# A change to a kernel

A Trainium2 kernel in raw Bass. Each change is traced through the code before it is run; then its result is given, and at the end why.

## The inputs

From the reference program:

~~~python
D_MODEL = 1024
BATCH = 1
SEQ = 256
DEPTH = 2
N_MIXERS = 2
N_HEADS = 8
HEAD_DIM = D_MODEL // N_HEADS
DIFF_HALF = HEAD_DIM // 2
MOBA_BLOCK = 256
MOBA_TOPK = 3
Q_BLOCK = 128
D_FF = -(-8 * D_MODEL // (3 * 256)) * 256
N_BUCKETS = 32
MAX_EXACT = N_BUCKETS // 2
MAX_DISTANCE = 2048
N_MOBA_LAYERS = (DEPTH + 1) // 2
N_DIFF_LAYERS = DEPTH // 2
RMS_EPS = 1e-6
NEG_INF = -1e30
DEPTH_2 = 1
D_MIX = D_MODEL
D_POOL = D_MIX // 2
D_LRU = D_MIX - D_POOL
POOL_WINDOWS = (2, 4, 8, 16)
N_POOL_GROUPS = len(POOL_WINDOWS)
POOL_GROUP_WIDTH = D_POOL // N_POOL_GROUPS
LRU_HEADS = 8
LRU_BLOCK = D_LRU // LRU_HEADS
CONV_WIDTH = 4
LRU_C = 8.0
D_FF_2 = 4 * D_MODEL
PLE_DIM = 256
D_IN_PROJ = D_POOL + D_LRU + D_LRU
_drawn_inputs = setup_inputs
def setup_inputs(seed=0):
    out = dict(first_inputs(seed))
    for name, value in second_inputs(seed + 1).items():
        if name != "x":
            out[name + "_2"] = value
    return out
def setup_inputs(seed=0):
    import zlib
    import numpy as np
    out = dict(_drawn_inputs(seed))
    spreads = {}
    factors = {'pool_b_2': 8.0,
     'pool_scale_2': 3.873,
     'conv_b_2': 8.0,
     'gate_a_b_2': 64.0,
     'gate_x_b_2': 64.0,
     'norm_ple_g_2': 36.693,
     'b_ple_gate_2': 200.0}
    for name, (base, spread) in spreads.items():
        noise = np.random.default_rng([zlib.crc32(name.encode()), seed]).standard_normal(out[name].shape)
        drawn = base * np.exp(spread * noise) if base else spread * noise
        out[name] = __import__('jax').numpy.asarray(drawn.astype(out[name].dtype))
    for name, factor in factors.items():
        out[name] = (out[name] * factor).astype(out[name].dtype)
    return out
~~~

## The kernel

This version passes the check below. Parts that the changes do not touch are left out, as marked.

~~~python
import math
from contextlib import ExitStack
import numpy as np
import concourse.bass as bass
from concourse import mybir
F32 = mybir.dt.float32
F32R = mybir.dt.float32r
BF16 = mybir.dt.bfloat16
ACT = mybir.ActivationFunctionType
ALU = mybir.AluOpType
AX_X = mybir.AxisListType.X
P = 128
D = 1024
KT = D // P
S = 256
ST = S // P
DEPTH = 2
HEADS = 8
HD = D // HEADS
HALF = HD // 2
D_FF = -(-8 * D // (3 * 256)) * 256
# ... lines 22 to 38 left out
PAIRS = HEADS // 2
FF_CHUNKS = D_FF // 256
UP_CHUNKS = D_FF_2 // 256
PER_LAYER = 3 * PAIRS + KT // 2 + 3 * FF_CHUNKS
ATTN = [l * PER_LAYER for l in range(DEPTH)]
OPROJ = [a + 3 * PAIRS for a in ATTN]
FFN = [o + KT // 2 for o in OPROJ]
# ... lines 46 to 54 left out
MISC = 3
FF_ACC = [4, 5, 6, 7]
OP_ACC = [0, 1, 2, 7]
# ... lines 58 to 63 left out
class Slab:
    def __init__(self, first, stride=0, i=0):
        self.first, self.stride, self.i = first, stride, i
    def __add__(self, k):
        return Slab(self.first + k, self.stride, self.i)
    @property
    def place(self):
        return self.first % RING
    @property
    def turn(self):
        return self.first // RING + (self.stride // RING) * self.i if self.stride else self.first // RING
    def plus(self, k):
        return self.first + k + self.stride * self.i if self.stride else self.first + k
# ... lines 77 to 92 left out
def build(nc, x, c, rel_bias, ada_w, ada_b, norm_g, moba_w_qkv, moba_w_o, diff_w_qkv, diff_w_o, diff_lambda,
# ... lines 94 to 96 left out
    V, A, T, G = nc.vector, nc.scalar, nc.tensor, nc.gpsimd
    ds = bass.ds
    LINE = 3 * P
    line_dram = nc.dram_tensor("bias_line", (HEADS, LINE), F32, kind="Internal").ap()
    with ExitStack() as ctx:
        def sb(name, shape, dt=F32):
            return ctx.enter_context(nc.sbuf_tensor(name, shape, dt))
        def sem(name):
            return ctx.enter_context(nc.semaphore(name))
# ... lines 106 to 110 left out
        xt = sb("xt", [P, KT, S])
        y = sb("y", [P, KT, S])
        sq = sb("sq", [P, 2, 2, S])
        h_hi = sb("h_hi", [P, KT, S], F32R)
        h_lo = sb("h_lo", [P, KT, S], F32R)
        o_hi = sb("o_hi", [P, KT, S], F32R)
        o_lo = sb("o_lo", [P, KT, S], F32R)
        silu_g = sb("silu_g", [P, 2, S])
        hid = sb("hid", [P, 2, S])
        hid_hi = sb("hid_hi", [P, 2, S], F32R)
        hid_lo = sb("hid_lo", [P, 2, S], F32R)
        qkv = sb("qkv", [P, 3, 2, S])
        bias = sb("bias", [P, HEADS, LINE])
        prob = sb("prob", [P, 4, LINE])
        pt = sb("pt", [P, 2, LINE])
# ... lines 126 to 128 left out
        ident = sb("ident", [P, P])
        flip = sb("flip", [P, P])
        ones = sb("ones", [P, P])
# ... lines 132 to 135 left out
        gain = sb("gain", [P, 4 * DEPTH, KT])
        rms = sb("rms", [P, S])
        rstd = sb("rstd", [P, S])
# ... lines 139 to 159 left out
        xb, gate_r, gate_i, a_t, th, mult = (view(n) for n in range(6))
# ... lines 161 to 173 left out
        ps = ctx.enter_context(nc.psum_tensor("ps", [P, 8, 512], F32))
        def acc(banks, t):
            return ps[:, banks[t // 2], (t % 2) * S:(t % 2) * S + S]
        slab_loaded = [sem(f"slab_loaded_{i}") for i in range(RING)]
        slab_hi, slab_lo, slab_done = sem("slab_hi"), sem("slab_lo"), sem("slab_done")
        first_mods = [sem(f"first_mods_{i}") for i in range(6)]
        ada_loaded = [sem(f"ada_loaded_{i}") for i in range(ADA_RING)]
        ada_acc, ada_zero, ada_reduced, mod_ready, gain_ready = (
            sem(n) for n in ("ada_acc", "ada_zero", "ada_reduced", "mod_ready", "gain_ready"))
        c_pair_ready = sem("c_pair_ready")
        rows_loaded, small_loaded, x_loaded = sem("rows_loaded"), sem("small_loaded"), sem("x_loaded")
        rowsA_loaded = sem("rowsA_loaded")
        ident_step, const_ready, diag_zero = sem("ident_step"), sem("const_ready"), sem("diag_zero")
# ... lines 187 to 193 stand in the diff
        acc_done, y_scaled = sem("acc_done"), sem("y_scaled")
# ... lines 195 to 202 stand in the diff
            sem(n) for n in ("silu_ready", "hid_ready", "hid_hi_ready", "hid_lo_ready", "acc_cleared"))
        relu_ready = sem("relu_ready")
        lam_step, lam_exp = sem("lam_step"), sem("lam_exp")
        lruc_exp, lruc_step = sem("lruc_exp"), sem("lruc_step")
        mix_out, conv_step, conv_done, gates_done, gates_out, lru_exp, lru_step, lru_mult, lru_scan = (
            sem(n) for n in ("mix_out", "conv_step", "conv_done", "gates_done", "gates_out", "lru_exp",
                             "lru_step", "lru_mult", "lru_scan"))
        pads_zero, pool_step, pool_done, pool_mm, pool_out, gelu_ready, lru_ready = (
            sem(n) for n in ("pads_zero", "pool_step", "pool_done", "pool_mm", "pool_out", "gelu_ready",
                             "lru_ready"))
        mix_hi, mix_ready = sem("mix_hi"), sem("mix_ready")
        p_turned, p_hi_ready, p_lo_ready = (sem(n) for n in ("p_turned", "p_hi_ready", "p_lo_ready"))
        proj_done, proj_out, gate_out, gate_mixed = (
            sem(n) for n in ("proj_done", "proj_out", "gate_out", "gate_mixed"))
        final_ready, final_turned, final_out, stored = (
            sem(n) for n in ("final_ready", "final_turned", "final_out", "stored"))
        out_act, out_dve, lru_in, inv_ready, rel_loaded, late_loaded = (
            sem(n) for n in ("out_act", "out_dve", "lru_in", "inv_ready", "rel_loaded", "late_loaded"))
        lam_loaded, bias_turned, bias_ready = sem("lam_loaded"), sem("bias_turned"), sem("bias_ready")
        def first_mod_place(m):
# ... lines 223 to 228 stand in the diff
            return w.rearrange("(j k p) n -> p j k n", p=P, k=2)[:, ds(j, 1)].rearrange("p j k n -> p (j k) n")
        w_qkv = [moba_w_qkv[0], diff_w_qkv[0]]
        w_o = [moba_w_o[0], diff_w_o[0]]
        as_cols = lambda t: t.rearrange("p (k n) -> p k n", k=KT)
# ... lines 233 to 237 left out
        def _(sp):
            def load(n, src, by_rows):
                if n.stride or n.first >= RING:
                    sp.wait_ge(slab_lo, n.plus(1 - RING))
                else:
                    sp.wait_ge(ada_acc, 2 * (n.first + 4))
                place = raw[:, n.place]
                sp.dma_start(as_rows(place) if by_rows else as_cols(place), src)\
# ... lines 246 to 249 left out
            def first_mod(m):
# ... lines 251 to 253 left out
                sp.dma_start(buffer, rows(ada_w[0][:, ds(m // 4 * D, D)], m % 4)).then_inc(done, 16)
# ... lines 255 to 272 left out
            for dst, r, n, src in vectors:
                sp.dma_start(dst[r:r + n, :], src).then_inc(rows_loaded, 16)
# ... lines 275 to 303 left out
            for dst, src in late:
                sp.dma_start(dst, src).then_inc(late_loaded, 16)
# ... lines 306 to 325 left out
        def _(pool):
            def load_ada(l, kp, col, place, need):
                pool.wait_ge(ada_acc, need)
                pool.dma_start(ada_raw[:, place], rows(ada_w[l][:, ds(col, D)], kp)).then_inc(ada_loaded[place], 16)
            G.memset(ident[:], 0.0).then_inc(ident_step, 1)
# ... lines 331 to 333 left out
            G.memset(flip[:], 0.0).then_inc(ident_step, 1)
# ... lines 335 to 337 left out
            G.memset(line[:], NEG_INF).then_inc(line_zero, 1)
            pool.wait_ge(line_zero, 1)
            pool.wait_ge(rel_ready, 1)
            for a, b, k in bucket_runs():
                last = G.tensor_copy(line[:, a:b], rel_t[:, k:k + 1].to_broadcast([HEADS, b - a]))
# ... lines 343 to 346 left out
            for first, at, width in ((0, 0, S), (P, S, P)):
                src = bass.AP(line_dram.tensor, first, [[1, P], [LINE, HEADS], [1, width]])
                pool.dma_start(bias[:, :, at:at + width], src).then_inc(bias_loaded, 16)
            for t in range(MAX_WINDOW):
                last = G.memset(inv_t[:, t:t + 1], 1.0 / (t + 1))
            last.then_inc(inv_ready, 1)
# ... lines 353 to 367 stand in the diff
                T.matmul(out_ap, hi_s, hi_m, start=start, stop=False, skip_group_check=True)
                T.matmul(out_ap, hi_s, lo_m, start=False, stop=False, skip_group_check=True)
                return T.matmul(out_ap, lo_s, hi_m, start=False, stop=stop, skip_group_check=True)
            def col_slab(n, h_base=None):
                pe.wait_ge(slab_lo, n.plus(1))
                wh, wl = as_cols(w_hi[:, n.place]), as_cols(w_lo[:, n.place])
                for k in range(KT):
                    if h_base is not None:
                        pe.wait_ge(h_ready, h_base + k + 1)
                    for o in range(2):
                        cs = slice(o * P, o * P + P)
# ... lines 379 to 381 left out
            def v_slab(n):
                pe.wait_ge(slab_lo, n.plus(1))
                wh, wl = as_cols(w_hi[:, n.place]), as_cols(w_lo[:, n.place])
                for k in range(KT):
                    for t in range(ST):
                        ts = slice(t * P, t * P + P)
# ... lines 388 to 394 stand in the diff
                    cs = slice(t * P, t * P + P)
                    for k in range(2):
                        last = three(acc(banks, t), wh[:, k, cs], wl[:, k, cs], hi[:, k], lo[:, k],
# ... lines 398 to 411 stand in the diff
                        last = T.matmul(ps[:, bank, s * KT + t:s * KT + t + 1], ada_sum[:, s, t * P:(t + 1) * P],
                                        ones[:, 0:1], start=True, stop=True)
                last.then_inc(ada_reduced, 1)
            def clear_acc(banks):
                for b in banks:
                    T.matmul(ps[:, b], zeros[:, 0:P], zeros[:], start=True, stop=True, skip_group_check=True)
            pe.wait_ge(ident_step, 2)
            pe.wait_ge(rowsA_loaded, 32)
            T.transpose(ps[:, 0, 0:ROW_C + KT], rowsA[0:ROW_C + KT, :], ident[0:ROW_C + KT, 0:ROW_C + KT])\
                .then_inc(tab_turned, 1)
            pe.wait_ge(rel_loaded, 16)
            T.transpose(ps[0:HEADS, 1, 0:N_BUCKETS], rel_rows[:], ident[0:N_BUCKETS, 0:N_BUCKETS])\
                .then_inc(rel_turned, 1)
            pe.wait_ge(x_loaded, 16)
            for b in range(4):
# ... lines 427 to 431 left out
                last.then_inc(x_turned, 1)
            pe.wait_ge(rows_loaded, 16 * N_VECTORS)
            T.transpose(ps[:, 2, 0:P], rowsB, ident[:]).then_inc(tab_turned, 1)
# ... lines 435 to 444 left out
            pe.wait_ge(x_ready, 4)
            pe.wait_ge(rms_ready, 1)
            pe.wait_ge(tab_ready, 3)
            for b, bank in enumerate(FLIP_BANKS):
                T.matmul(ps[:, bank], flip[:], bias_flat[:, b * 512:(b + 1) * 512], start=True, stop=True)\
# ... lines 450 to 452 left out
            for l in range(DEPTH):
                units = 1 + l
                def turn_probs(pairs):
                    pe.wait_ge(p_ready, pairs)
                    for hh in range(2):
# ... lines 458 to 469 stand in the diff
                        last = T.matmul(ps[:, MISC, hh * S + P:(hh + 1) * S], v[:, 1, hs], pt[:, hh, S:S + P],
                                        start=False, stop=True, skip_group_check=True)
                    last.then_inc(pv_done, 1)
                def head_squares(pairs):
                    pe.wait_ge(head_sq, pairs)
                    T.matmul(ps[:, MISC], ones[:], silu_g[:].rearrange("p a b -> p (a b)"), start=True, stop=True)\
                        .then_inc(head_sum, 1)
                def scores(need):
                    pe.wait_ge(qkv_out, need)
                    q, k = qkv[:, 0], qkv[:, 1]
                    for hh in range(2):
                        for cc in range(units):
                            if l == 0:
                                rs = slice(0, P)
                                late, early = ps[:, 4, hh * S:(hh + 1) * S], ps[:, 5, hh * P:(hh + 1) * P]
# ... lines 485 to 491 left out
                def pair(j, n, first):
# ... lines 493 to 504 left out
                pair(0, Slab(ATTN[l]), True)
                with pe.Fori(1, PAIRS) as j:
                    pair(j, Slab(ATTN[l], 3, j), False)
# ... lines 508 to 510 left out
                for j in range(KT // 2):
                    if j == 2:
# ... lines 513 to 516 left out
                            reduce_mods(5, 3)
                        else:
                            pe.wait_ge(ada_acc, 2 * 48)
                            reduce_mods(5, 1)
# ... lines 521 to 534 stand in the diff
                    pe.wait_ge(ada_acc, 2 * 24)
                    reduce_mods(MISC, 1)
                with pe.Fori(0, (FF_CHUNKS - 1) // 2) as i:
                    for c2 in range(2):
                        n = Slab(FFN[l] + 2 + 3 * c2, 6, i)
                        pe.wait_ge(hid_ready, i * 2 + (FF_CHUNKS * l + c2 + 1))
                        col_slab(n)
                        col_slab(n + 1)
                        if l == 0 and c2 == 1:
                            pe.wait_ge(ada_acc, i * 8 + 2 * 28)
# ... lines 545 to 554 stand in the diff
                if s == 3:
                    pe.wait_ge(mix_out, 1)
# ... lines 557 to 563 stand in the diff
                                    xb[:, t], start=True, stop=True)
                last.then_inc(gates_done, 1)
            pe.wait_ge(mix_out, 3)
            col_slab(Slab(MIX_IN + 4))
# ... lines 568 to 570 left out
            for t in range(CT):
                last = T.matmul(ps[:, 4 + t // 2, (t % 2) * S:(t % 2) * S + S], small_w[:, 2, t], pool_d[:, t],
                                start=True, stop=True)
            last.then_inc(pool_mm, 1)
            pe.wait_ge(gates_out, 4)
            pe.wait_ge(mix_out, 6)
            for j in range(KT // 2):
# ... lines 578 to 584 stand in the diff
            col_slab(Slab(MLP), 8 * 5)
            with pe.Fori(0, (UP_CHUNKS - 1) // 3) as i:
                for c3 in range(3):
                    n = Slab(MLP + 1 + 2 * c3, 6, i)
# ... lines 589 to 591 left out
                    row_slab(n + 1, FF_ACC, hid_hi[:], hid_lo[:], False, False)
            for o in range(2):
                for t in range(ST):
                    last = T.transpose(ps[:, MISC, o * S + t * P:o * S + (t + 1) * P], p_in[:, t, o * P:(o + 1) * P],
                                       ident[:])
# ... lines 597 to 603 stand in the diff
            pe.wait_ge(proj_out, 4)
            for j in range(4):
                if j == 3:
                    pe.wait_ge(gate_out, 1)
                col_slab(Slab(PLE_GATE + j), 8 * 6 if j == 0 else None)
            sum_squares(11)
            for half in range(2):
                pe.wait_ge(final_ready, 4 * half + 4)
                for t in range(ST):
                    for f in range(4):
                        last = T.transpose(ps[:, 4 + 2 * t + half, f * P:(f + 1) * P],
                                           y[:, 4 * half + f, t * P:(t + 1) * P], ident[:])
                    last.then_inc(final_turned, 1)
        @block.scalar
        def _(act):
            def split_hi(n):
                if n.first >= N_SLABS:
                    return
                act.wait_ge(slab_loaded[n.place], n.turn * 16 + 16)
# ... lines 623 to 647 stand in the diff
                    if shift is None:
                        A.activation(h_hi[:, t], y[:, t], ACT.Copy).then_inc(h_hi_ready, 1)
                    else:
                        A.activation(h_hi[:, t], y[:, t], ACT.Identity, bias=mods[:, shift, t:t + 1])\
                            .then_inc(h_hi_ready, 1)
            act.wait_ge(tab_ready, 1)
            A.activation(c_act[:], tabA[:, ROW_C:ROW_C + KT], ACT.Silu).then_inc(c_ready, 1)
            for b in range(4):
                act.wait_ge(x_turned, b + 1)
                A.activation(xt[:, 2 * b:2 * b + 2], ps[:, 4 + b], ACT.Copy).then_inc(x_ready, 1)
            act.wait_ge(const_ready, 3)
            norm_x(0, 0)
            for b, bank in enumerate(FLIP_BANKS):
                act.wait_ge(bias_turned, b + 1)
                A.activation(bias_flat[:, b * 512:(b + 1) * 512], ps[:, bank], ACT.Copy).then_inc(bias_ready, 1)
# ... lines 663 to 665 left out
            for l in range(DEPTH):
                units = 1 + l
                def exps(pairs):
                    act.wait_ge(s_negmax, pairs)
                    for u in range(2 * units):
                        A.activation(prob[:, u, 0:S], prob[:, u, 0:S], ACT.Exp, bias=maxes[:, 0, u:u + 1],
                                     accum_out=sums[:, 0, u:u + 1])
                        last = A.activation(prob[:, u, S:S + P], prob[:, u, S:S + P], ACT.Exp,
# ... lines 674 to 681 stand in the diff
                        A.activation(o_hi[:, at], ps[:, MISC], ACT.Copy).then_inc(o_hi_ready, 1)
                    else:
                        A.activation(hid[:], ps[:, MISC], ACT.Copy).then_inc(head_copied, 1)
                        A.activation(silu_g[:], ps[:, MISC], ACT.Square).then_inc(head_sq, 1)
                def heads_rms(j):
                    act.wait_ge(head_sum, j)
                    A.activation(sq[:, 0], ps[:, MISC], ACT.Sqrt, bias=eps[:, 0:1], scale=1.0 / HD)\
                        .then_inc(head_rms, 1)
                def heads_hi(j, at):
                    act.wait_ge(head_norm, j)
                    A.activation(o_hi[:, at], hid[:], ACT.Copy).then_inc(o_hi_ready, 1)
                def pair(j, n, first):
# ... lines 694 to 696 left out
                    A.activation(qkv[:, 0], ps[:, n.place], ACT.Copy, scale=(HALF if l else HD) ** -0.5)\
# ... lines 698 to 700 left out
                    A.activation(qkv[:, 1], ps[:, (n + 1).place], ACT.Copy).then_inc(qkv_out, 1)
                    if not first:
# ... lines 703 to 709 left out
                    A.activation(qkv[:, 2], ps[:, (n + 2).place], ACT.Copy).then_inc(qkv_out, 1)
                    if l and not first:
                        heads_hi(j, ds(2 * j - 2, 2))
                pair(0, Slab(ATTN[l]), True)
                with act.Fori(1, PAIRS) as j:
                    pair(j, Slab(ATTN[l], 3, j), False)
                pairs = PAIRS * (l + 1)
                n = Slab(OPROJ[l])
                split_hi(n + 2)
                split_hi(n + 3)
                copy_turned(pairs)
                heads_out(pairs, slice(6, 8))
                if l:
                    heads_rms(PAIRS)
# ... lines 724 to 730 stand in the diff
                    act.wait_ge(slab_done, n.plus(1))
                    A.activation(silu_g[:], ps[:, n.place], ACT.Silu).then_inc(silu_ready, 1)
                def hidden_hi(chunk):
                    act.wait_ge(hid_ready, chunk)
                    A.activation(hid_hi[:], hid[:], ACT.Copy).then_inc(hid_hi_ready, 1)
                A.preload_act_table(ACT.Silu)
                n = Slab(FFN[l])
# ... lines 738 to 740 left out
                hidden_hi(FF_CHUNKS * l + 1)
                with act.Fori(0, (FF_CHUNKS - 1) // 2) as i:
                    for c2 in range(2):
                        n = Slab(FFN[l] + 2 + 3 * c2, 6, i)
                        split_hi(n + 2)
                        gated(n, 0)
                        split_hi(n + 3)
                        split_hi(n + 4)
# ... lines 749 to 755 stand in the diff
                    act.wait_ge(lam_step, 2)
                    A.activation(lam_s[:, 2:4], lam_s[:, 0:2], ACT.Exp).then_inc(lam_exp, 1)
                    act.wait_ge(lruc_step, 2)
                    A.activation(lruc[:, 2], lruc[:, 1], ACT.Exp).then_inc(lruc_exp, 1)
            n = Slab(MIX_IN)
            def branch(s, dst, func):
                act.wait_ge(slab_done, MIX_IN + s + 1)
                A.activation(dst, ps[:, (MIX_IN + s) % RING], func).then_inc(mix_out, 1)
            split_hi(n + 2)
            act.wait_ge(pads_zero, 2)
            branch(0, ul[:, 0:2, PADC:PADC + S], ACT.Copy)
            split_hi(n + 3)
            branch(1, ul[:, 2:4, PADC:PADC + S], ACT.Copy)
            split_hi(n + 4)
            branch(2, up[:, 0:2, PADW:PADW + S], ACT.Copy)
# ... lines 771 to 788 left out
            A.activation(mult[:], th[:], ACT.Sqrt, scale=-1.0).then_inc(lru_mult, 1)
# ... lines 790 to 794 left out
            A.activation(o_hi[:, 0:CT], pool_d[:], ACT.Copy).then_inc(mix_hi, 1)
            split_hi(n + 9)
            act.wait_ge(lru_ready, 1)
            A.activation(o_hi[:, CT:2 * CT], lru_h[:], ACT.Copy).then_inc(mix_hi, 1)
# ... lines 799 to 803 left out
            def rectified(n):
                act.wait_ge(slab_done, n.plus(1))
                A.activation(silu_g[:], ps[:, n.place], ACT.Relu).then_inc(relu_ready, 1)
# ... lines 807 to 810 left out
            A.activation(hid_hi[:], hid[:], ACT.Copy).then_inc(hid_hi_ready, 1)
            with act.Fori(0, (UP_CHUNKS - 1) // 3) as i:
                for c3 in range(3):
# ... lines 814 to 819 left out
                    A.activation(hid_hi[:], hid[:], ACT.Copy).then_inc(hid_hi_ready, 1)
# ... lines 821 to 823 left out
            A.activation(hid_hi[:], ps[:, MISC], ACT.Copy).then_inc(p_hi_ready, 1)
            norm_banks = [0, 1, 2, 4]
            norm_x(10, 6)
            for b in range(4):
# ... lines 828 to 831 left out
                A.activation(proj[:, 2 * b:2 * b + 2], ps[:, norm_banks[b]], ACT.Copy).then_inc(proj_out, 1)
# ... lines 833 to 846 left out
            for t in range(ST):
                act.wait_ge(final_turned, t + 1)
                A.activation(out_tok[:, t, 0:512], ps[:, 4 + 2 * t], ACT.Copy).then_inc(out_act, 1)
        @block.vector
        def _(dve):
# ... lines 852 to 881 left out
            def gain_of(i):
# ... lines 883 to 885 left out
                V.scalar_tensor_tensor(out=gain[:, i], in0=mods[:, g], scalar=1.0 if k % 2 == 0 else 0.0,
                                       in1=tabB[:, R_NORM + i * KT:R_NORM + (i + 1) * KT], op0=ALU.add,
                                       op1=ALU.mult).then_inc(gain_ready, 1)
            def inverse_rms(k):
                dve.wait_ge(rms_ready, k + 1)
                V.reciprocal(rstd[:], rms[:]).then_inc(rstd_ready, 1)
                dve.wait_ge(rstd_ready, k + 1)
            def h_input(k, i, gains, shift, split_first=False):
                if not split_first:
                    inverse_rms(k)
                def low(t):
# ... lines 897 to 900 left out
                    else:
                        V.scalar_tensor_tensor(out=h_lo[:, t], in0=y[:, t], scalar=mods[:, shift, t:t + 1],
                                               in1=h_hi[:, t].bitcast(F32), op0=ALU.add, op1=ALU.subtract)\
                            .then_inc(h_ready, 1)
                for t in range(KT):
                    V.scalar_tensor_tensor(out=y[:, t], in0=xt[:, t], scalar=gains[:, t:t + 1], in1=rstd[:],
                                           op0=ALU.mult, op1=ALU.mult).then_inc(h_norm, 1)
# ... lines 908 to 911 left out
                low(KT - 1)
            def bank_done(b, sums, slab):
                if b < 3:
# ... lines 915 to 932 stand in the diff
                    V.tensor_tensor(xt[:, 2 * b:2 * b + 2], xt[:, 2 * b:2 * b + 2],
                                    ps[:, banks[b]].rearrange("p (o s) -> p o s", o=2), ALU.add)\
                        .then_inc(x_ready, 1)
            V.memset(ones[:], 1.0).then_inc(const_ready, 1)
# ... lines 937 to 957 left out
            dve.wait_ge(gain_ready, 1)
            h_input(0, 0, gain[:, 0], SH_A, split_first=True)
            split_lo(Slab(1))
            for l in range(DEPTH):
                units = 1 + l
                def biased(pairs, h0):
# ... lines 964 to 982 left out
                    V.tensor_reduce(sums[:, 1, 0:U], prob[:, 0:U, S:S + P], AX_X, ALU.max).then_inc(s_max, 1)
                    dve.wait_ge(s_max, pairs)
                    V.tensor_scalar(maxes[:, :, 0:U], sums[:, :, 0:U], -1.0, None, ALU.mult).then_inc(s_negmax, 1)
                def normalised(pairs, j):
# ... lines 987 to 997 left out
                    V.tensor_scalar(rsums[:, :, 1:4:2], rsums[:, :, 1:4:2], neg_lam[:, 0:1], None, ALU.mult)\
                        .then_inc(s_mixed, 1)
                    dve.wait_ge(s_mixed, j * 2 - 1)
                    for hh in range(2):
                        for part, at in ((0, slice(0, S)), (1, slice(S, S + P))):
                            u = 2 * hh + 1
                            last = V.tensor_scalar(prob[:, u, at], prob[:, u, at], rsums[:, part, u:u + 1],
                                                   None, ALU.mult)
                    last.then_inc(s_mixed, 1)
                    dve.wait_ge(s_mixed, j * 2)
                    for hh in range(2):
                        for part, at in ((0, slice(0, S)), (1, slice(S, S + P))):
                            u = 2 * hh
                            last = V.scalar_tensor_tensor(out=prob[:, u, at], in0=prob[:, u, at],
# ... lines 1012 to 1020 stand in the diff
                        V.tensor_tensor(o_lo[:, at], ps[:, MISC].rearrange("p (h s) -> p h s", h=2),
                                        o_hi[:, at].bitcast(F32), ALU.subtract).then_inc(o_ready, 1)
                    else:
                        V.tensor_tensor(o_lo[:, at], hid[:], o_hi[:, at].bitcast(F32), ALU.subtract)\
                            .then_inc(o_ready, 1)
                def heads_normalised(j):
                    dve.wait_ge(head_rms, j)
                    V.reciprocal(sq[:, 1], sq[:, 0]).then_inc(head_rstd, 1)
                    dve.wait_ge(head_rstd, j)
                    V.scalar_tensor_tensor(out=hid[:], in0=hid[:], scalar=subln[:, 0:1], in1=sq[:, 1],
                                           op0=ALU.mult, op1=ALU.mult).then_inc(head_norm, 1)
                def pair(j, n, first):
                    pairs = j + PAIRS * l
                    split_lo(n + 2)
                    V.tensor_copy(c_pair[:], c_act[:, ds(2 * j, 2)]).then_inc(c_pair_ready, 1)
                    dve.wait_ge(c_pair_ready, pairs + 1)
                    cs = [c_pair[:, k:k + 1] for k in range(2)]
                    def step_ada(c3):
                        if l == 0:
                            ada(j * 3 + (8 + c3), c3, j * 16 + 16, c3, cs, first)
                        elif c3 == 0:
                            ada(j + 44, 2, j * 16 + 16 * 6, 0, cs, first)
# ... lines 1043 to 1053 stand in the diff
                    if l and not first:
                        heads_normalised(j)
                    step_ada(2)
                    normalised(pairs + 1, j + 1)
                    if l and not first:
                        heads_low(pairs, ds(2 * j - 2, 2))
                pair(0, Slab(ATTN[l]), True)
                with dve.Fori(1, PAIRS) as j:
                    pair(j, Slab(ATTN[l], 3, j), False)
                pairs = PAIRS * (l + 1)
# ... lines 1064 to 1070 stand in the diff
                split_lo(n + 4)
                dve.wait_ge(ada_reduced, 3 if l == 0 else 10)
                if l == 0:
                    for s in range(3):
# ... lines 1075 to 1077 left out
                    ada_static(20, 0)
                    ada_static(21, 0)
                else:
                    mod(11, 5, 0)
# ... lines 1082 to 1088 stand in the diff
                    dve.wait_ge(slab_done, n.plus(2))
                    if not isinstance(chunk, int) or chunk > 1:
                        dve.wait_ge(hid_lo_ready, chunk - 1)
                    V.tensor_tensor(hid[:], silu_g[:], ps[:, (n + 1).place].rearrange("p (o s) -> p o s", o=2),
                                    ALU.mult).then_inc(hid_ready, 1)
                def hidden_lo(chunk):
                    dve.wait_ge(hid_hi_ready, chunk)
                    V.tensor_tensor(hid_lo[:], hid[:], hid_hi[:].bitcast(F32), ALU.subtract)\
                        .then_inc(hid_lo_ready, 1)
                n = Slab(FFN[l])
# ... lines 1099 to 1103 left out
                hidden(n, FF_CHUNKS * l + 1)
# ... lines 1105 to 1109 left out
                with dve.Fori(0, (FF_CHUNKS - 1) // 2) as i:
                    for c2 in range(2):
# ... lines 1112 to 1126 left out
                        if l == 0 and c2 == 1:
                            dve.wait_ge(ada_reduced, i + 5)
                            V.tensor_tensor(mods[:, ds(i + 6, 1)], ps[:, MISC:MISC + 1, 0:KT],
                                            tabA[:, ds(i * KT + 6 * KT, KT)].rearrange("p (a b) -> p a b", a=1),
                                            ALU.add).then_inc(mod_ready, 1)
                split_lo(Slab(FFN[l] + 3 * FF_CHUNKS + 1))
                if l == 0:
# ... lines 1134 to 1136 left out
                    V.tensor_tensor(lam_prod[:], lam_in[:, 0:4:2], lam_in[:, 1:4:2], ALU.mult).then_inc(lam_step, 1)
                    V.tensor_scalar(lruc[:, 0], tabC[:, R_L:R_L + CT], -1.0, None, ALU.mult).then_inc(lruc_step, 1)
                    V.tensor_scalar(subln[:], tabC[:, R_SUBLN:R_SUBLN + 1], 1.0 - LAMBDA_INIT, None, ALU.mult)
                    dve.wait_ge(lam_step, 1)
                    V.tensor_reduce(lam_s[:, 0:2], lam_prod[:], AX_X, ALU.add).then_inc(lam_step, 1)
# ... lines 1142 to 1148 stand in the diff
                    V.tensor_tensor(lam_s[:, 0:1], lam_s[:, 3:4], lam_s[:, 2:3], ALU.subtract).then_inc(lam_step, 1)
                    dve.wait_ge(lam_step, 3)
                    V.tensor_scalar(neg_lam[:], lam_s[:, 0:1], -LAMBDA_INIT, None, ALU.add).then_inc(lam_step, 1)
                    dve.wait_ge(lam_step, 4)
# ... lines 1153 to 1159 left out
                    step(V.tensor_scalar(s1, u, 2.0, None, ALU.add))
                    step(V.reciprocal(s1, s1))
                    step(V.tensor_tensor(s1, s1, u, ALU.mult))
                    step(V.tensor_tensor(s2, s1, s1, ALU.mult))
                    step(V.tensor_scalar(q, s2, 1.0 / 17, None, ALU.mult))
# ... lines 1165 to 1205 left out
            src = up
            for g in range(len(POOL_WINDOWS)):
                dst, lag = win[g % 2], 1 << g
                V.tensor_tensor(dst[:, g:CT, PADW:], src[:, g:CT, PADW:], src[:, g:CT, PADW - lag:PADW - lag + S],
                                ALU.add).then_inc(pool_step, 1)
                dve.wait_ge(pool_step, g + 1)
                src = dst
# ... lines 1213 to 1225 left out
            V.tensor_tensor(gate_i[:], gate_i[:], xb[:], ALU.mult).then_inc(lru_in, 1)
            dve.wait_ge(lru_exp, 1)
            V.tensor_tensor(mult[:], a_t[:], a_t[:], ALU.mult).then_inc(lru_step, 1)
# ... lines 1229 to 1233 left out
            V.memset(mult[:, :, 0:1], 1.0).then_inc(lru_in, 1)
            dve.wait_ge(lru_in, 2)
            V.tensor_tensor(gate_i[:], gate_i[:], mult[:], ALU.mult).then_inc(lru_in, 1)
# ... lines 1237 to 1248 left out
            V.tensor_tensor(o_lo[:, 0:CT], pool_d[:], o_hi[:, 0:CT].bitcast(F32), ALU.subtract).then_inc(mix_ready, 1)
            dve.wait_ge(mix_out, 6)
            dve.wait_ge(lru_scan, 1)
            V.tensor_tensor(lru_h[:], lru_h[:], gelu_t[:], ALU.mult).then_inc(lru_ready, 1)
# ... lines 1253 to 1261 left out
            def squared(relus, chunk):
                dve.wait_ge(relu_ready, relus)
                dve.wait_ge(hid_lo_ready, chunk - 1)
                V.tensor_tensor(hid[:], silu_g[:], silu_g[:], ALU.mult).then_inc(hid_ready, 1)
            def squared_lo(chunk):
                dve.wait_ge(hid_hi_ready, chunk)
                V.tensor_tensor(hid_lo[:], hid[:], hid_hi[:].bitcast(F32), ALU.subtract).then_inc(hid_lo_ready, 1)
# ... lines 1269 to 1288 left out
            for j in range(4):
                js = slice(2 * j, 2 * j + 2)
                dve.wait_ge(gate_out, j + 1)
                V.tensor_tensor(proj[:, js], gate[:], proj[:, js], ALU.mult).then_inc(gate_mixed, 1)
                dve.wait_ge(gate_mixed, j + 1)
                V.tensor_tensor(xt[:, js], xt[:, js], proj[:, js], ALU.add).then_inc(x_ready, 1)
                split_lo(Slab(PLE_GATE + j + 3))
            inverse_rms(11)
            for t in range(KT):
                V.scalar_tensor_tensor(out=y[:, t], in0=xt[:, t], scalar=tabB[:, R_FINAL + t:R_FINAL + t + 1],
                                       in1=rstd[:], op0=ALU.mult, op1=ALU.mult).then_inc(final_ready, 1)
# ... lines 1300 to 1319 left out
~~~

## The check

Each version is built for the chip and then run in the instruction-level simulator with its race detector on. The run must end, and the outputs must be finite and agree with the reference within bounds. A version can fail by a data race, a semaphore race, a deadlock, NaN or inf, wrong values, a read of memory that it has not written, or a refusal by the build. The simulator fills memory that was never written with NaN and refuses most reads of bytes that still belong to an earlier tile. The race detector takes semaphore waits and drains, with what follows from them, as order. Queue order serves between TensorE's matmuls and transposes, except in the row-tile case below; on another engine it does not order a compute instruction's write after an earlier compute instruction's read, whatever the distance. It also counts as data races, when nothing orders them, two engines on one PSUM bank and 32-partition quadrant, reads included; two matmuls from different row tiles of one tiling mode into one bank and quadrant; and two Pool instructions in which different Q7 cores both read or both write the same 16 partitions, the cores being counted from each operand's start partition. A wait on an engine's compute instruction covers its earlier compute instructions. Most reads of SBUF or PSUM bytes last written under another tensor's name are refused, padding included.

## Change 1, to the kernel above

~~~diff
--- before.py
+++ after.py
@@ -187,7 +187,8 @@
         tab_turned, tab_ready, c_ready = sem("tab_turned"), sem("tab_ready"), sem("c_ready")
         rel_turned, rel_ready, line_zero, line_ready, line_stored, bias_loaded = (
             sem(n) for n in ("rel_turned", "rel_ready", "line_zero", "line_ready", "line_stored", "bias_loaded"))
-        x_turned, x_ready = sem("x_turned"), sem("x_ready")
+        x_turned, x_ready, x_pool_ready, y_gained = (
+            sem(n) for n in ("x_turned", "x_ready", "x_pool_ready", "y_gained"))
         sq_ready, sq_used, sum_done, rms_ready, rstd_ready = (
             sem(n) for n in ("sq_ready", "sq_used", "sum_done", "rms_ready", "rstd_ready"))
         h_norm, h_hi_ready, h_ready = sem("h_norm"), sem("h_hi_ready"), sem("h_ready")
@@ -195,8 +196,8 @@
         qkv_out, s_done, s_biased, s_max, s_negmax, s_exp, s_rsum, s_mixed, p_ready = (
             sem(n) for n in ("qkv_out", "s_done", "s_biased", "s_max", "s_negmax", "s_exp", "s_rsum",
                              "s_mixed", "p_ready"))
-        pt_done, pt_act, pt_dve, pv_done, o_hi_ready, o_ready = (
-            sem(n) for n in ("pt_done", "pt_act", "pt_dve", "pv_done", "o_hi_ready", "o_ready"))
+        pt_done, pt_ready, pv_done, o_hi_ready, o_ready = (
+            sem(n) for n in ("pt_done", "pt_ready", "pv_done", "o_hi_ready", "o_ready"))
         head_copied, head_sq, head_sum, head_rms, head_rstd, head_norm = (
             sem(n) for n in ("head_copied", "head_sq", "head_sum", "head_rms", "head_rstd", "head_norm"))
         silu_ready, hid_ready, hid_hi_ready, hid_lo_ready, acc_cleared = (
@@ -223,6 +224,14 @@
             if 3 <= m < 6:
                 return raw[:, m - 3].rearrange("p (k n) -> p k n", k=2), first_mods[m % 6]
             return ada_raw[:, (m + 1) % ADA_RING], first_mods[m % 6]
+        def wait_x(engine, update, b):
+            if 1 <= update <= 4:
+                if b < 2:
+                    engine.wait_ge(x_pool_ready, 2 * (update - 1) + b + 1)
+                else:
+                    engine.wait_ge(x_ready, 2 + 2 * update + b - 1)
+            else:
+                engine.wait_ge(x_ready, (4 * update if update == 0 else 4 * update - 8) + b + 1)
         def cols(w, start):
             return w.rearrange("(k p) n -> p k n", p=P)[:, :, ds(start, 256)]
         def rows(w, j):
@@ -353,15 +362,24 @@
             with pool.Fori(0, PAIRS) as j:
                 for c3 in range(3):
                     load_ada(0, j, (G_A + c3) * D, c3, j * 6 + 2 * (8 + c3 - 2))
+            def add_y_pairs(i):
+                for b in range(2):
+                    pair = slice(2 * b, 2 * b + 2)
+                    pool.wait_ge(y_scaled, 4 * i + b + 1)
+                    G.tensor_tensor(xt[:, pair], xt[:, pair], y[:, pair], ALU.add).then_inc(x_pool_ready, 1)
             for m in range(20, 24):
                 load_ada(0, m % 4, G_F * D, (m + 1) % 3, 2 * (m - 2))
+            add_y_pairs(0)
             with pool.Fori(0, 5) as i:
                 for kp in range(4):
                     load_ada(1, kp, i * D, (kp + 1) % 2, i * 8 + 2 * (24 + kp - 1))
+            add_y_pairs(1)
             with pool.Fori(0, PAIRS) as j:
                 load_ada(1, j, G_F * D, 2, j * 2 + 2 * 44)
             pool.wait_ge(o_ready, DEPTH * PAIRS)
             G.memset(qkv[:], 0.0).then_inc(diag_zero, 1)
+            add_y_pairs(2)
+            add_y_pairs(3)
         @block.tensor
         def _(pe):
             def three(out_ap, hi_s, lo_s, hi_m, lo_m, start, stop):
@@ -388,7 +406,7 @@
                         last = three(ps[:, n.place, t * 256:(t + 1) * 256], h_hi[:, k, ts], h_lo[:, k, ts],
                                      wh[:, k], wl[:, k], k == 0 and t == 0, k == KT - 1)
                 last.then_inc(slab_done, 1)
-            def row_slab(n, banks, hi, lo, first, final):
+            def row_slab(n, banks, hi, lo, first, final, norm=None):
                 pe.wait_ge(slab_lo, n.plus(1))
                 wh, wl = as_rows(w_hi[:, n.place]), as_rows(w_lo[:, n.place])
                 for t in range(KT):
@@ -398,14 +416,21 @@
                                      first and k == 0 and t % 2 == 0, final and k == 1)
                     if final and t % 2 == 1 and t < KT - 1:
                         last.then_inc(acc_done, 1)
+                        if norm is not None and t > 1:
+                            sum_pair(norm, t // 2 - 1)
                 last.then_inc(slab_done, 1)
+                if norm is not None:
+                    sum_pair(norm, 2)
+                    sum_pair(norm, 3)
+            def sum_pair(norm, b):
+                pe.wait_ge(sq_ready, 4 * norm + b + 1)
+                for o in range(2):
+                    last = T.matmul(ps[:, MISC, 0:S], ones[:], sq[:, b % 2, o], start=b == 0 and o == 0,
+                                    stop=b == 3 and o == 1, skip_group_check=True)
+                last.then_inc(sq_used, 1)
             def sum_squares(norm):
                 for b in range(KT // 2):
-                    pe.wait_ge(sq_ready, 4 * norm + b + 1)
-                    for o in range(2):
-                        last = T.matmul(ps[:, MISC, 0:S], ones[:], sq[:, b % 2, o], start=b == 0 and o == 0,
-                                        stop=b == 3 and o == 1)
-                    last.then_inc(sq_used, 1)
+                    sum_pair(norm, b)
             def reduce_mods(bank, slots, first=0):
                 for s in range(first, slots):
                     for t in range(KT):
@@ -458,12 +483,13 @@
                         u, b = hh * units, 5 + hh
                         T.transpose(ps[:, b, 0:P], prob[:, u, S:S + P], ident[:])
                         T.transpose(ps[:, b, P:2 * P], prob[:, u, 0:P], ident[:])
-                        T.transpose(ps[:, b, 2 * P:3 * P], prob[:, u, P:2 * P], ident[:]).then_inc(pt_done, 1)
+                        last = T.transpose(ps[:, b, 2 * P:3 * P], prob[:, u, P:2 * P], ident[:])
+                    last.then_inc(pt_done, 1)
                 def attend(pairs):
                     pe.wait_ge(qkv_out, pairs * 3)
                     v = qkv[:, 2]
+                    pe.wait_ge(pt_ready, pairs)
                     for hh in range(2):
-                        pe.wait_ge((pt_act, pt_dve)[hh], pairs)
                         hs = slice(hh * HD, hh * HD + HD)
                         T.matmul(ps[:, MISC, hh * S:(hh + 1) * S], v[:, 0, hs], pt[:, hh, 0:S],
                                  start=True, stop=False, skip_group_check=True)
@@ -521,14 +547,14 @@
                             head_squares(PAIRS)
                     pe.wait_ge(o_ready, PAIRS * l + j + 1)
                     js = slice(2 * j, 2 * j + 2)
-                    row_slab(Slab(OPROJ[l] + j), OP_ACC, o_hi[:, js], o_lo[:, js], j == 0, j == 3)
-                sum_squares(1 + 4 * l)
+                    row_slab(Slab(OPROJ[l] + j), OP_ACC, o_hi[:, js], o_lo[:, js], j == 0, j == 3,
+                             1 + 4 * l if j == 3 else None)
                 sum_squares(2 + 4 * l)
-                pe.wait_ge(y_scaled, 8 * (2 * l + 1))
+                pe.wait_ge(y_gained, 4 * (2 * l + 1))
                 clear_acc(FF_ACC)
-                def down(n, chunks, final):
+                def down(n, chunks, final=False):
                     pe.wait_ge(hid_lo_ready, chunks)
-                    row_slab(n, FF_ACC, hid_hi[:], hid_lo[:], False, final)
+                    row_slab(n, FF_ACC, hid_hi[:], hid_lo[:], False, final, 3 + 4 * l if final else None)
                 col_slab(Slab(FFN[l]), 8 * (2 * l + 1))
                 col_slab(Slab(FFN[l] + 1))
                 if l == 0:
@@ -545,10 +571,9 @@
                             pe.wait_ge(mod_ready, i + 6)
                             reduce_mods(MISC, 1)
                         down(n + 2, i * 2 + (FF_CHUNKS * l + c2 + 1), False)
-                down(Slab(FFN[l] + 3 * FF_CHUNKS - 1), FF_CHUNKS * (l + 1), True)
                 if l == 0:
                     pe.wait_ge(mod_ready, 11)
-                sum_squares(3 + 4 * l)
+                down(Slab(FFN[l] + 3 * FF_CHUNKS - 1), FF_CHUNKS * (l + 1), True)
                 sum_squares(4 + 4 * l)
             hb = 8 * 4
             for s in range(4):
@@ -557,7 +582,7 @@
                 col_slab(Slab(MIX_IN + s), hb if s == 0 else None)
             pe.wait_ge(conv_done, 1)
             pe.wait_ge(late_loaded, 16 * N_LATE)
-            pe.wait_ge(y_scaled, 32)
+            pe.wait_ge(y_gained, 16)
             for g in range(2):
                 for t in range(CT):
                     last = T.matmul(ps[:, 4 + 2 * g + t // 2, (t % 2) * S:(t % 2) * S + S], small_w[:, g, t],
@@ -578,7 +603,7 @@
                 pe.wait_ge(mix_ready, j // 2 + 1)
                 js = slice(2 * j, 2 * j + 2)
                 row_slab(Slab(MIX_OUT + j), OP_ACC, o_hi[:, js], o_lo[:, js], j == 0, j == 3)
-            pe.wait_ge(x_ready, 4 * 6)
+            wait_x(pe, 5, 3)
             clear_acc(FF_ACC)
             sum_squares(9)
             H0 = DEPTH * FF_CHUNKS
@@ -597,7 +622,7 @@
             last.then_inc(p_turned, 1)
             pe.wait_ge(hid_lo_ready, H0 + UP_CHUNKS)
             row_slab(Slab(MLP + 2 * UP_CHUNKS - 1), FF_ACC, hid_hi[:], hid_lo[:], False, True)
-            pe.wait_ge(x_ready, 4 * 6 + 1)
+            wait_x(pe, 6, 0)
             pe.wait_ge(p_lo_ready, 1)
             row_slab(Slab(PLE_PROJ), [0, 1, 2, 4], hid_hi[:], hid_lo[:], True, True)
             sum_squares(10)
@@ -623,25 +648,33 @@
                 if n.stride or n.first >= RING:
                     act.wait_ge(slab_done, n.plus(1 - RING))
                 A.activation(w_hi[:, n.place], raw[:, n.place], ACT.Copy).then_inc(slab_hi, 1)
-            def norm(k, src, wait):
+            def norm(k, src, wait, after=None):
                 A.preload_act_table(ACT.Sqrt)
                 for b in range(KT // 2):
                     wait(b)
                     if 4 * k + b >= 2:
                         act.wait_ge(sq_used, 4 * k + b - 1)
                     A.activation(sq[:, b % 2], src(b), ACT.Square).then_inc(sq_ready, 1)
+                    if after:
+                        after(b)
                 act.wait_ge(sq_used, 4 * k + 4)
                 A.activation(rms[:], ps[:, MISC, 0:S], ACT.Sqrt, bias=eps[:, 0:1], scale=1.0 / D)\
                     .then_inc(rms_ready, 1)
             def norm_x(k, update):
-                norm(k, lambda b: xt[:, 2 * b:2 * b + 2], lambda b: act.wait_ge(x_ready, 4 * update + b + 1))
-            def norm_y(k, i, banks, slab):
+                norm(k, lambda b: xt[:, 2 * b:2 * b + 2], lambda b: wait_x(act, update, b))
+            def norm_y(k, i, banks, slab, gains, gains_done):
+                def gained(b):
+                    if b == 0:
+                        act.wait_ge(gain_ready, gains_done)
+                    for t in (2 * b, 2 * b + 1):
+                        last = A.activation(y[:, t], acc(banks, t), ACT.Copy, scale=gains[:, t:t + 1])
+                    last.then_inc(y_gained, 1)
                 def complete(b):
                     if b < 3:
                         act.wait_ge(acc_done, 3 * i + b + 1)
                     else:
                         act.wait_ge(slab_done, slab + 1)
-                norm(k, lambda b: ps[:, banks[b]].rearrange("p (o s) -> p o s", o=2), complete)
+                norm(k, lambda b: ps[:, banks[b]].rearrange("p (o s) -> p o s", o=2), complete, gained)
             def h_high(i, shift):
                 for t in range(KT):
                     act.wait_ge(h_norm, 8 * i + t + 1)
@@ -674,8 +707,8 @@
                                             bias=maxes[:, 1, u:u + 1], accum_out=sums[:, 1, u:u + 1])
                     last.then_inc(s_exp, 1)
                 def copy_turned(pairs):
-                    act.wait_ge(pt_done, pairs * 2 - 1)
-                    A.activation(pt[:, 0], ps[:, 5, 0:LINE], ACT.Copy).then_inc(pt_act, 1)
+                    act.wait_ge(pt_done, pairs)
+                    A.activation(pt[:], ps[:, 5:7, 0:LINE], ACT.Copy).then_inc(pt_ready, 1)
                 def heads_out(pairs, at):
                     act.wait_ge(pv_done, pairs)
                     if l == 0:
@@ -724,7 +757,7 @@
                     heads_hi(PAIRS, slice(6, 8))
                 split_hi(n + 4)
                 split_hi(n + 5)
-                norm_y(1 + 4 * l, 2 * l, OP_ACC, OPROJ[l] + 3)
+                norm_y(1 + 4 * l, 2 * l, OP_ACC, OPROJ[l] + 3, gain[:, 4 * l + 1], 2 + 4 * l)
                 norm_x(2 + 4 * l, 2 * l + 1)
                 h_high(2 * l + 1, 6 * l + SH_F)
                 def gated(n, chunk):
@@ -749,7 +782,7 @@
                         act.wait_ge(slab_done, n.plus(3))
                         hidden_hi(i * 2 + (FF_CHUNKS * l + c2 + 2))
                 split_hi(Slab(FFN[l] + 3 * FF_CHUNKS + 1))
-                norm_y(3 + 4 * l, 2 * l + 1, FF_ACC, FFN[l] + 3 * FF_CHUNKS - 1)
+                norm_y(3 + 4 * l, 2 * l + 1, FF_ACC, FFN[l] + 3 * FF_CHUNKS - 1, gain[:, 4 * l + 3], 4 + 4 * l)
                 norm_x(4 + 4 * l, 2 * l + 2)
                 h_high(2 * l + 2, 6 * (l + 1) + SH_A if l == 0 else None)
                 if l == 0:
@@ -915,18 +948,16 @@
                     dve.wait_ge(acc_done, 3 * sums + b + 1)
                 else:
                     dve.wait_ge(slab_done, slab + 1)
-            def add_y(k, i, banks, gains):
+            def add_y(k, i):
                 inverse_rms(k)
-                for t in range(KT):
-                    V.scalar_tensor_tensor(out=y[:, t], in0=acc(banks, t), scalar=gains[:, t:t + 1], in1=rstd[:],
-                                           op0=ALU.mult, op1=ALU.mult).then_inc(y_scaled, 1)
-                    if t % 2 and t > 1:
-                        add_pair(i, t // 2 - 1)
-                add_pair(i, 3)
-            def add_pair(i, b):
-                dve.wait_ge(y_scaled, 8 * i + 2 * b + 2)
-                V.tensor_tensor(xt[:, 2 * b:2 * b + 2], xt[:, 2 * b:2 * b + 2], y[:, 2 * b:2 * b + 2], ALU.add)\
-                    .then_inc(x_ready, 1)
+                rb = rstd[:].rearrange("p (o s) -> p o s", o=1).to_broadcast([P, 2, S])
+                for b in range(4):
+                    pair = slice(2 * b, 2 * b + 2)
+                    dve.wait_ge(y_gained, 4 * i + b + 1)
+                    V.tensor_tensor(y[:, pair], y[:, pair], rb, ALU.mult).then_inc(y_scaled, 1)
+                    if b > 1:
+                        dve.wait_ge(y_scaled, 4 * i + b + 1)
+                        V.tensor_tensor(xt[:, pair], xt[:, pair], y[:, pair], ALU.add).then_inc(x_ready, 1)
             def add_acc(sums, banks, slab):
                 for b in range(4):
                     bank_done(b, sums, slab)
@@ -1012,9 +1043,6 @@
                                                           scalar=rsums[:, part, u:u + 1], in1=prob[:, u + 1, at],
                                                           op0=ALU.mult, op1=ALU.add)
                     last.then_inc(p_ready, 1)
-                def copy_turned(pairs):
-                    dve.wait_ge(pt_done, pairs * 2)
-                    V.tensor_copy(pt[:, 1], ps[:, 6, 0:LINE]).then_inc(pt_dve, 1)
                 def heads_low(pairs, at):
                     dve.wait_ge(o_hi_ready, pairs)
                     if l == 0:
@@ -1043,11 +1071,9 @@
                     step_ada(0)
                     split_lo(n + 3)
                     step_ada(1)
-                    if not first:
-                        copy_turned(pairs)
-                        if l == 0:
-                            heads_low(pairs, ds(2 * j - 2, 2))
                     split_lo(n + 4)
+                    if l == 0 and not first:
+                        heads_low(pairs, ds(2 * j - 2, 2))
                     if l == 0 and first:
                         dve.wait_ge(bias_ready, 6)
                     biased(pairs + 1, 2 * j)
@@ -1064,7 +1090,6 @@
                 n = Slab(OPROJ[l])
                 split_lo(n + 2)
                 split_lo(n + 3)
-                copy_turned(pairs)
                 if l:
                     heads_normalised(PAIRS)
                 heads_low(pairs, slice(6, 8))
@@ -1082,7 +1107,7 @@
                     gain_of(7)
                 split_lo(n + 5)
                 dve.wait_ge(gain_ready, 3 if l == 0 else 8)
-                add_y(1 + 4 * l, 2 * l, OP_ACC, gain[:, 4 * l + 1])
+                add_y(1 + 4 * l, 2 * l)
                 h_input(2 + 4 * l, 2 * l + 1, gain[:, 4 * l + 2], 6 * l + SH_F)
                 def hidden(n, chunk):
                     dve.wait_ge(silu_ready, chunk)
@@ -1142,7 +1167,7 @@
                     dve.wait_ge(lruc_step, 1)
                     V.tensor_tensor(lruc[:, 1], tabC[:, R_L:R_L + CT], lruc[:, 0], ALU.min).then_inc(lruc_step, 1)
                     dve.wait_ge(gain_ready, 7)
-                add_y(3 + 4 * l, 2 * l + 1, FF_ACC, gain[:, 4 * l + 3])
+                add_y(3 + 4 * l, 2 * l + 1)
                 if l == 0:
                     h_input(4, 2, gain[:, 4], 6 + SH_A)
                     dve.wait_ge(lam_exp, 1)
~~~

### Trace

1. The diff, hunk by hunk:
 - Semaphores: `x_pool_ready` and `y_gained` are added. `pt_act` and `pt_dve` merge into `pt_ready`.
 - `wait_x(engine, update, b)` maps an update and a pair to a semaphore and a count.
 - Pool: `add_y_pairs(0..3)` adds y pairs 0 and 1 into `xt`, the first two calls placed between the `ada` loads, the others after them.
 - PE: `row_slab(..., norm)` and `sum_pair` put sums into bank MISC=3 inside the last slab. `pt_done` rises once per pair. `attend` waits `pt_ready`. The `y_scaled` waits become `y_gained`, and `mod_ready` 11 is waited before the last `down`. The `x_ready` waits go through `wait_x`.
 - ACT: `gained(b)` writes `y` from PSUM times gain, and `copy_turned` copies banks 5 and 6 in one instruction.
 - DVE: `add_y` multiplies `y` pairs by `rstd` and adds pairs 2 and 3. Its `copy_turned` goes, and `heads_low` for l=0 follows `split_lo(n + 4)`.

2. Counts of `x_ready`. ACT gives 4 at the start, and each of updates 1 to 4 now gives 2 (b=2, 3). `2 + 2 * update + b - 1`: update 1 gives 5 and 6, update 4 gives 11 and 12. Update 5 is `4*5 - 8 + b + 1` = 13..16, update 6 b=0 is 17. The old 24 and 25 were update 5 b=3 and update 6 b=0, so `wait_x(pe, 5, 3)` and `wait_x(pe, 6, 0)` match. The Pool count `2*(update-1)+b+1` is 1, 2 up to 7, 8, equal to two per call. The remaining literal `pe.wait_ge(x_ready, 4)` concerns update 0.

3. Counts of `y_scaled` and `y_gained`. Each is now 4 per call, i=0..3. Pool waits `4*i+b+1` (1, 2; then 5, 6; up to 13, 14). PE waits `y_gained` at 4 for l=0 and 12 for l=1, and 16 in the mixer. All agree with i = 2l, 2l+1.

4. Can the Pool queue block? Call 0 stands after the loads of m=20..23, whose largest need is 2*(23-2)=42, i.e. `ada` 0..20. DVE runs `ada_static(20, 0)` and `ada_static(21, 0)` before `add_y`, so Pool passes them. The next loads need up to 32+2*26=84, and PE waits 88 at i=4 inside the FF loop, so DVE performs them before its second `add_y`. Call 1 then waits `y_scaled` 5. The l=1 loads need 88..94, met after 44..47 `ada` steps, the first count before the pairs and the others in them. `o_ready` 8 precedes the third `add_y`, so calls 2 and 3 follow. No cycle.

5. Does PE lock up inside the last slab? At t=1 `acc_done` rises; at t=3 PE waits `sq_ready` 4*norm+1. ACT must have reached `norm_y`. Before it stands `split_hi(n + 5)`, with a RING that fits places 0..2 below MISC (its definition is left out): it needs slab OPROJ+2, not OPROJ+3. In the FF case `split_hi` of slab FFN+34 needs FFN+31, and the last is FFN+32. Square b=0 needs `acc_done` and the already met `sq_used` 4k - 1, so `sum_pair(0)` runs. Then `gained(0)` waits `gain_ready`.

6. Can that `gain_ready` wait hang? For l=0, i=0 it is 2. DVE needs `ada_reduced` 3 from PE at j=2, before slab j=3, and `split_lo(n + 4)`, also independent of slab 3. For i=1 the count is 4; for i=2 and 3 it is 6 and 8, while DVE itself waited for 3, 7, 8. That the fourth gain is index 3 rests on lines left out; ascending order fits the waits 3, 7, 8. DVE's way to 7 needs `split_lo` of FFN+34, free of the last slab. Square b=2 waits `sq_used` 4k+1, given by `sum_pair(0)` at t=3. Square b=3 waits `slab_done`, raised before `sum_pair(2)`. It closes.

7. The moved `pe.wait_ge(mod_ready, 11)`. The eleventh comes from DVE at i=4, c2=1, after `ada_reduced` 9. PE issues that reduction before the chunk-10 `down`. ACT's `hidden_hi(11)` needs slab FFN+29 only, so nothing on the DVE path visible needs the last slab. The wait also orders DVE's read of MISC before the new `start=True` there.

8. MISC at OPROJ j=3. Earlier readers in the attention are `heads_out` on ACT, for l=1 also `heads_rms` on ACT, and for l=0 `heads_low` on DVE. PE waits `o_ready` 4 (8 for l=1) before slab 3, and that DVE write follows `o_hi_ready`, hence ACT's reads. Norm 2 writes MISC after `sq_ready` 9, which ACT raises after its Sqrt read of MISC. The skill page on PSUM says a first matmul clears bits of its own bank only, so the open groups in 0, 1, 2, 7 keep theirs.

9. PSUM reads in `gained`. ACT reads bank b after `acc_done` b+1 while PE is in the next bank or MISC; banks differ. DVE no longer reads them. `clear_acc(FF_ACC)` touches 4..7: bank 7 is covered by `y_gained`. Does DVE's read of bank 5 for mods lose its cover with `y_scaled`? No: `sum_squares(2 + 4 * l)` stands before, and its `sq_ready` for b=2 follows `x_ready` from DVE, which comes after those reads.

10. `y` hazards. ACT writes `y` in `gained`; the former readers are ACT and DVE in `h_high` and `low`. The chain `h_ready` → PE → `acc_done` orders them. Pool's reads of `y` are ordered by `x_pool_ready`, waited in `norm_x`. DVE rewrites `y[:, 0:4]` in `h_input` after `rms_ready`, which follows both ACT waits on Pool. Good.

11. `xt` and `rstd` hazards. Pool writes `xt` after `y_scaled`, whose wait covers DVE's earlier `h_input` reads, and DVE's `inverse_rms` had covered ACT's Squares. DVE reads Pool's result after `rms_ready`. `V.reciprocal(rstd[:]...)` overwrites `rstd` after multiplies that read it: `rms_ready` of `norm_x` follows `x_ready` for b=3, which follows `y_scaled` 4i+4. `add_acc` later also comes behind norm 8. Both Pool operands start at partition 0, so each core keeps its own partitions.

12. Removed DVE `copy_turned`: it also held DVE until PE had transposed `prob`, before `biased` rewrites `prob`. For l=0 `heads_low` still waits `o_hi_ready`, behind `pv_done`, behind the transposes. For l=1 that wait comes after `normalised`. The cover left would be a scores wait in `biased`, lines left out. Scores need `prob`'s predecessor out of banks 5 and 6: the old DVE copy of bank 6 preceded `biased`, so PE's turn had to precede the scores it writes to the same banks. A wait on scores then covers the transposes.

13. `pt`: ACT's write waits `pt_done` = pairs, and PE's earlier `attend` reads stand before those transposes. `attend` waits `pt_ready` before either half, so its later matmuls into 5 and 6 keep at least the former cover. The shapes agree: `[P, 2, LINE]` against `ps[:, 5:7, 0:LINE]`. Moving `heads_low` behind `split_lo(n + 4)` makes it wait for an ACT split that needs slab n+1 and no `o_ready`; no cycle shows.

14. Legality. `scale=gains[:, t:t + 1]` is a per-partition pointer, which the ScalarE page allows; Copy takes no bias pointer here. `rb` is a `[P,2,S]` broadcast in SBUF. Pool's operands are all SBUF. The values are the same product.

15. No fault was found. The riskiest new access is the `prob` rewrite in l=1 without `pt_done`, expected to be closed by the scores order; next is Pool's `xt` write, closed by `pool.wait_ge(y_scaled, 4 * i + b + 1)`. The forecast is a pass, with the left-out scores and gain lines as the remaining doubt.

Verdict before the run: it passes the check (chance of passing: 83 in 100).

### Result

The version failed with a data race.

~~~text
RaceCondition: Single-core race (core 0)
WRITE(hid) without proper synchronization with prior op READ(hid) which is DVE instruction #378, but this WRITE is only synchronized with DVE instructions through #377.
Prior Instruction I-5805 : DVE TensorTensor out=[dt.float32r@o_lo_set:R[DVE_tmp_5814][[2048, 128], [1, 512]]] in=[dt.float32@hid_set:[[512, 128], [1, 512]], dt.float32@o_hi_set:R[DVE_tmp_5812][[2048, 128], [1, 512]]] op=AluOpType.subtract  update:S[o_ready]++1
Current Instruction I-4581 : ACT Activation wait:S[pv_done]>=R[Activation_tmp_4576] out=[dt.float32@hid_set:[[512, 128], [1, 512]]] in=[dt.float32@ps_set+1536:[[4096, 128], [1, 512]], 0, 1, 0] func=ActivationFunctionType.Copy  update:S[head_copied]++1
~~~

## Trying a fix

The message says that ACT's I-4581, the `hid` copy in `heads_out`, overwrites what DVE's #378 (I-5805, `heads_low`, raising `o_ready`) still reads; the write is ordered only behind #377. In l=1 DVE runs `normalised(pairs + 1, j + 1)`, whose last instruction raises `p_ready`, then `heads_low`. Thus `p_ready`, the transposes, `pt_done`, ACT's copy, `pt_ready` and `pv_done` reach only #377. Formerly `attend` also waited `pt_dve`, raised by DVE's `copy_turned` in the next pair, after that `heads_low`. Replacing it by ACT's `pt_ready` lost the cover. The repair must order the copy after the previous `heads_low`: `o_ready` at `pairs - 1`. The l=0 `heads_low` reads MISC but precedes `biased`, so `p_ready` covers it.

~~~diff
--- before.py
+++ after.py
@@ -715,4 +715,5 @@
                         A.activation(o_hi[:, at], ps[:, MISC], ACT.Copy).then_inc(o_hi_ready, 1)
                     else:
+                        act.wait_ge(o_ready, pairs - 1)
                         A.activation(hid[:], ps[:, MISC], ACT.Copy).then_inc(head_copied, 1)
                         A.activation(silu_g[:], ps[:, MISC], ACT.Square).then_inc(head_sq, 1)
~~~

`o_ready` rises once per `heads_low`, so counts 4 to 7 serve pairs 5 to 8. The wait also covers ACT's own earlier read in `heads_hi`, through `o_hi_ready`. The previous `heads_low` needs only `heads_hi` of the preceding iteration, so no cycle shows. The remaining risk is the argument of the left-out call to `heads_out`, likely `pairs`, and a later race that this one hid, such as one in the mixer; a pass is likely. Chance of passing: 83 in 100.

The patched version passed the check.

The run confirms that the added wait closes the race, and no second fault followed; the patched version was not run on a chip. This cures the fault and gives up only ACT's overlap with the previous `heads_low`. A wait for `o_ready` at `pairs - 1` in layer 1's `attend` would give the same order, as `pt_dve` did; it was not run. The forecast's "needs only `heads_hi` of the preceding iteration" fails for count 4: that `heads_low` ends layer 0's attention and waits for `heads_out`, which in layer 0 raises `o_hi_ready` itself.

## Why change 1 failed

A semaphore raised by a compute instruction covers its engine's earlier compute instructions, so replacing one by another engine's can uncover reads of buffers that it never named. The rule comes from the stated check. The Trainium skill's architecture overview also says engines run in parallel and unsynchronised access is a real hazard. On a chip the order is truly missing, but transposes, a copy and matmuls stand between, so whether the write overtakes the read is not known.

The trace in hindsight. Step 12 went wrong. It listed `prob` as what the removed DVE `copy_turned` protected, and even noted that for l=1 the `heads_low` wait "comes after `normalised`", but never asked what `pt_dve` had published to others. Step 13 compared `pt_ready` with the old waits for `pt` and banks 5 and 6, and no step visited `hid` in layer 1. Its "at least the former cover" holds for the accesses to those banks, but not for the order behind DVE's `heads_low`, which `pt_dve` had also given.

The reported write stands in the loop, since its wait count is held in a register, and part of that loop body is left out. By the printed lines, the tail has the same hole. The last loop trip issues `normalised(8, 4)` and then `heads_low(7, ...)`; ACT's `heads_out(8, slice(6, 8))` waits for `pv_done` 8, which follows DVE only up to the instruction that raises `p_ready` 8.

Step 15 therefore ranked the wrong access as riskiest: the patched version passes without any change to `prob`, so in the simulator that suspicion was no fault. The semaphore counts in steps 2 and 3 recount correctly. Step 7 misstates one need: before `hidden_hi(11)` ACT waits `slab_done` at `n.plus(3)` with n = FFN+29, so slab FFN+31 must be done, not FFN+29 only; its conclusion stands, because the last slab is FFN+32.

To carry over. When an engine's copy and its semaphore are handed to another engine, list every earlier access that the semaphore also covered, on the old engine and on the engines that it had waited for. Then find, for each conflicting access behind that chain (here the write of `hid`), an order that still covers the earlier one.
